# A change to a kernel

A Trainium2 kernel in Tile. Each change is traced through the code before it is run; then its result is given, and at the end why.

## The inputs

From the reference program:

~~~python
D_MODEL = 2048
BATCH = 1
SEQ = 256
DEPTH = 1
HEAD_DIM = 128
N_HEADS = D_MODEL // HEAD_DIM
N_KV_HEADS = 4
ROPE_DIM = HEAD_DIM // 4
ROPE_THETA = 500000.0
N_IDX_HEADS = 16
IDX_DIM = 64
IDX_ROPE_DIM = IDX_DIM // 4
TOPK_MAX = 256
Q_BLOCK = 128
D_RNN = (4 * D_MODEL // 3) // 256 * 256
LRU_BLOCKS = 16
LRU_BLOCK = D_RNN // LRU_BLOCKS
CONV_WIDTH = 4
LRU_C = 8.0
D_FF = (8 * D_MODEL // 3 + 255) // 256 * 256
LN_EPS = 1e-5
DN_ALPHA = (2.0 * DEPTH) ** 0.25
DN_BETA = (8.0 * DEPTH) ** -0.25
IN_WIDTHS = (N_HEADS * HEAD_DIM, N_KV_HEADS * HEAD_DIM, N_KV_HEADS * HEAD_DIM,
             N_IDX_HEADS * IDX_DIM, IDX_DIM, N_IDX_HEADS, D_RNN, D_RNN, 2 * D_MODEL)
IN_TOTAL = sum(IN_WIDTHS)
kernel_name = "hybrid_dsa_rglru_macaron_deepnorm"
_drawn_inputs = setup_inputs
def setup_inputs(seed: int = 0) -> dict:
    key = jax.random.key(seed)
    ks = jax.random.split(key, 24)
    f32 = jnp.float32
    L = DEPTH
    def nrm(k, shape, fan_in, mult=1.0):
        return jax.random.normal(k, shape, f32) * (fan_in ** -0.5) * mult
    def gain(k):
        return 1.0 + 0.02 * jax.random.normal(k, (L, D_MODEL), f32)
    def bias(k, n):
        return 0.02 * jax.random.normal(k, (L, n), f32)
    u = jax.random.uniform(ks[13], (L, D_RNN), f32, minval=0.9, maxval=0.999)
    s = u ** (1.0 / LRU_C)
    lru_lambda = jnp.log(s) - jnp.log1p(-s)
    return {
        "x": jax.random.normal(ks[0], (BATCH, SEQ, D_MODEL), f32),
        "positions": jnp.tile(jnp.arange(SEQ, dtype=jnp.int32)[None, :], (BATCH, 1)),
        "ffn1_w_in": nrm(ks[1], (L, D_MODEL, 2 * D_FF), D_MODEL),
        "ffn1_w_out": nrm(ks[2], (L, D_FF, D_MODEL), D_FF, DN_BETA),
        "ln1_g": gain(ks[3]),
        "ln1_b": bias(ks[4], D_MODEL),
        "w_in": nrm(ks[5], (L, D_MODEL, IN_TOTAL), D_MODEL),
        "conv_w": nrm(ks[6], (L, CONV_WIDTH, D_RNN), CONV_WIDTH),
        "conv_b": bias(ks[7], D_RNN),
        "lru_wa": nrm(ks[8], (L, LRU_BLOCKS, LRU_BLOCK, LRU_BLOCK), LRU_BLOCK),
        "lru_ba": bias(ks[9], D_RNN),
        "lru_wx": nrm(ks[10], (L, LRU_BLOCKS, LRU_BLOCK, LRU_BLOCK), LRU_BLOCK),
        "lru_bx": bias(ks[11], D_RNN),
        "lru_lambda": lru_lambda,
        "w_attn_branch": nrm(ks[12], (L, N_HEADS * HEAD_DIM, D_MODEL), N_HEADS * HEAD_DIM),
        "w_rnn_branch": nrm(ks[14], (L, D_RNN, D_MODEL), D_RNN),
        "w_out": nrm(ks[15], (L, D_MODEL, D_MODEL), D_MODEL, DN_BETA),
        "ln2_g": gain(ks[16]),
        "ln2_b": bias(ks[17], D_MODEL),
        "ffn2_w_in": nrm(ks[18], (L, D_MODEL, 2 * D_FF), D_MODEL),
        "ffn2_w_out": nrm(ks[19], (L, D_FF, D_MODEL), D_FF, DN_BETA),
        "ln3_g": gain(ks[20]),
        "ln3_b": bias(ks[21], D_MODEL),
    }
def setup_inputs(seed=0):
    import zlib
    import numpy as np
    out = dict(_drawn_inputs(seed))
    spreads = {}
    factors = {'ln1_g': 2.724,
     'conv_b': 4.052,
     'lru_ba': 45.345,
     'lru_bx': 34.224,
     'ln2_g': 2.877,
     'ln2_b': 2.797,
     'ln3_g': 8.268,
     'ln3_b': 7.957}
    for name, (base, spread) in spreads.items():
        noise = np.random.default_rng([zlib.crc32(name.encode()), seed]).standard_normal(out[name].shape)
        drawn = base * np.exp(spread * noise) if base else spread * noise
        out[name] = __import__('jax').numpy.asarray(drawn.astype(out[name].dtype))
    for name, factor in factors.items():
        out[name] = (out[name] * factor).astype(out[name].dtype)
    return out
~~~

## The kernel

This version passes the check below. Parts that the changes do not touch are left out, as marked.

~~~python
from collections import deque
from contextlib import ExitStack, nullcontext
import concourse.bass as bass
import concourse.tile as tile
from concourse import mybir
from concourse._compat import with_exitstack
F32 = mybir.dt.float32
F32R = mybir.dt.float32r
I32 = mybir.dt.int32
AF = mybir.ActivationFunctionType
OP = mybir.AluOpType
AX = mybir.AxisListType.X
P = 128
S = 256
D = 2048
FF = 5632
NK = D // P
NKF = FF // P
NB = 4
NBK = NKF // NB
NH = 16
NKV = 4
NIH = 16
RNN = 2560
NR = RNN // P
EPS = 1e-5
ALPHA = 2.0 ** 0.25
THETA = 500000.0
TOPK = 64
NEG = -1e30
TAKEN = -3e38
ATT_SCALE = 128.0 ** -0.5
WI_SCALE = 16.0 ** -0.5 * 64.0 ** -0.5
LRU_C = 8.0
GRP = 4
TPG = NR // GRP
LB = RNN // 16
LX = LB - P
COLS = {}
# ... lines 40 to 44 left out
NCOLS = _n
LAG = 2
PRE_PACE = 3.8, 4.8
PRE_WAIT = 0
PRE_OFF = 12
U_BUFS = 49
T_BUFS = 8
RAW_BUFS = 6
K0_BUFS = 4
K1_BUFS = 3
HL_BUFS = 5
AHEAD = 4
LOADS = 4
FORMS = ("p1q3", "p2", "q5p7", "q4p6")
QUADS = {f: f + "u" for f in FORMS}
LASTS = (None, QUADS[FORMS[-1]])
HOMES = {"P1": 0, "Q5": 1}
QUARTERS = {"P1": 0, "Q5": 1, "P6": 3, "P2": 2}
ORDER = (0, 1, 3, 2)
BEFORE = {"Q5": ("P1", 0, 1), "P6": ("Q5", 0, 3), "Q4": ("P2", 0, 2)}
SUMS = 2
PIECE = 1024
FAST = (1, 2, 3)
MADE = {1: (1,), **{n: (0, 3) for n in range(2, 7)}}
WGA, WAB, WRB, WO = (), (0, 1, 2, 3,), (0, 1, 2, 3,), (0, 1, 2,)
STEADY = ("o H P6 o Q3 P6 Q3 o P6 o Q3 P2 o P7 o P7 "
          "P7 P2 P2 c Q4 o Q4 h c Q4 h o h c h h c")
EARLY = ("c c c c c c c c c c c c c c c c",
         "P1 P1 Q5 Q5 P6 Q3 P6 Q3 o o P2 P7 o P7 o P2 c o c o c Q4 c Q4 c h c h c h c h h c h h")
FOUR = ("o H P6 o P6 Q3 P6 P6 o Q3 o P7 Q3 P7 o P7 Q3 P7 P2 o P2 Q4 h P2 o Q4 h h P2 o Q4 h h Q4 h h")
LAST = "o H o P6 Q3 P6 Q3 o o P6 Q3 P2 P7 P7 P7 P2 P2 c Q4 Q4 c Q4 c c o o"
def chunks(layer, n):
    if n == 0:
        return ()
    if n == 1:
        return FAST[:2]
    return (1, 0, 2, 3) if layer == 2 and len(MADE.get(n, ())) == 2 else FAST
def wide_plan(layer):
    def fast(n):
        return chunks(layer, n) if n < NBK else ()
    def group(n, *items):
        return [(n, f, fast(n)[i]) for f, i in items if i < len(fast(n))]
    def head(n):
        return group(n, *((f, i) for i in range(4) for f in ("P1", "Q5")))
    def steps(n):
        return LAST if n == NBK - 1 else EARLY[n] if n < 2 else FOUR if len(fast(n)) == 4 else STEADY
    plan = []
    for n in range(NBK):
        fill = [(n, "o", 0)]
        h = head(n + 1)[:-1]
        plain = [(n, "c", k) for k in range(NK) if k // 4 not in fast(n)]
        left = {}
        for f in steps(n).split():
            i = left[f] = left.get(f, -1) + 1
            plan += (fill if f == "o" else plain[i:i + 1] if f == "c" else h[i:i + 1] if f == "h"
                     else head(n)[-1:] if f == "H" else group(n, (f, i)))
    return plan
def mixed_plan(n, chunks, lead=None):
    plain = [("c", k) for q in range(n // 4) if q not in chunks for k in (4 * q, 4 * q + 2)]
    forms = [(f, q) for q in chunks for f in FORMS]
    lead = len(plain) - len(forms) if lead is None else lead
    plan, plain = plain[:lead], plain[lead:]
    for f in forms:
        plan += [f] + plain[:1]
        plain = plain[1:]
    return plan
MIXED = {"wG": {nb: mixed_plan(NK, (0,)) for nb in WGA},
# ... lines 112 to 114 left out
FILLS = [(n, nb, k) for n in range(NBK - 1) for nb in range(4 if n < NBK - 2 else 2) for k in (0, 2)]
PLANS = {layer: wide_plan(layer) for layer in (1, 2)}
for _layer, _plan in PLANS.items():
    _own = [p for p in _plan if p[1] != "o"]
    assert len(_plan) - len(_own) == len(FILLS)
    assert len(set(_own)) == len(_own)
    assert set(_own) == {(n, f, k) for n in range(NBK) for k in chunks(_layer, n) for f in ("P1", "P2", "Q3", "Q4", "Q5", "P6", "P7")} | {
        (n, "c", k) for n in range(NBK) for k in range(NK) if k // 4 not in chunks(_layer, n)}
FINAL = ((2, NKF - 2 * NB, NKF - NB), (0, NKF - NB, NKF), (1, NKF - NB, NKF), (2, NKF - NB, NKF),
         (3, NKF - 2 * NB, NKF))
LAG_T, LAG_T0 = 2, 5
LAG_LN = 3
WARM = 12
WARM_END = 13
PIECE = 1024
class Weights:
# ... lines 131 to 134 left out
        self.raw = {}
        self.made = {}
        self.time = 0.0
# ... lines 138 to 149 left out
    def key(self, i):
        ap, form = self.pieces[i]
        return id(ap) if form and not isinstance(form, tuple) else i
    def wide_form(self, form):
        return isinstance(form, tuple) and form[1] not in self.made
    def size(self, i):
        ap, form = self.pieces[i]
        return ap.shape[1] if not form else 512 if form == QUADS["p2"] else PIECE
    def home(self, j):
        if j is None:
            return self.pool.tile([P, PIECE], F32, name=f"raw{self.loaded}", tag="raw", bufs=RAW_BUFS)
        return self.fast_pool.tile([P, PIECE], F32, name=f"k{j}_{self.loaded}", tag=f"k{j}", bufs=(K0_BUFS, K1_BUFS)[j])
    def load_to(self, i):
        nc = self.nc
        while self.loaded <= min(i, len(self.pieces) - 1):
# ... lines 165 to 175 left out
            elif k not in self.raw:
# ... lines 177 to 179 left out
                elif n == S:
                    t = self.pool.tile([P, 3 * P], F32, name=f"raw{self.loaded}", tag="at", bufs=2)
                else:
                    t = self.pool.tile([P, PIECE], F32, name=f"raw{self.loaded}", tag="raw", bufs=RAW_BUFS)
# ... lines 184 to 193 left out
    def ahead(self, n=AHEAD):
        i = self.cur
        while n and i + 1 < len(self.pieces):
            i += 1
            n -= self.size(i) != S
        return i
    def add(self, q, i, j):
        v = self.quarter[q, i]
        self.nc.vector.tensor_tensor(v, v, self.quarter[q, j], op=OP.add)
    def sums_to(self, i):
        while self.added <= min(i, self.loaded - 1):
            form = self.pieces[self.added][1]
            if self.wide_form(form):
                f, q = form
                if f in BEFORE:
                    before, a, b = BEFORE[f]
                    if (before, q) not in self.done:
                        return
                    self.done.remove((before, q))
# ... lines 213 to 227 left out
        else:
            t = self.quarter.pop((q, 1 if form == "P7" else 0))
        return t
    def small(self, name):
        return self.pool.tile([P, 512], F32, name=name, tag="u", bufs=U_BUFS)
    def quads(self, k, form):
        v = self.nc.vector
        b = self.raw[k]
        if form == QUADS["p1q3"]:
            t = self.sums[k] = [self.small(f"wq{self.split}_{j}") for j in range(2)]
            for d, a in zip(t, (b[0], b[3])):
                v.tensor_tensor(d, a, b[1], op=OP.add)
            return b[0], b[3]
        t = self.sums[k]
        if form == QUADS["p2"]:
            v.tensor_tensor(b[1], t[1], b[0], op=OP.add)
            return b[2:3]
        if form == QUADS["q5p7"]:
            v.tensor_tensor(b[0], b[1], b[2], op=OP.add)
            return t
        del self.sums[k]
        return b[:2]
    def split_to(self, i, step=None):
        nc = self.nc
        step = step or self.step
        while self.split <= min(i, len(self.pieces) - 1):
            form = self.pieces[self.split][1]
            self.load_to(self.split)
            k = self.key(self.split)
            n = self.size(self.split)
            if n == S:
                h, l = (self.fast_pool.tile([P, S], F32R, name=f"{c}{self.split}", tag="t", bufs=T_BUFS) for c in ("wh", "wl"))
            else:
                h = self.pool.tile([P, PIECE], F32R, name=f"wh{self.split}", tag="wh", bufs=HL_BUFS)
                l = self.pool.tile([P, PIECE], F32R, name=f"wl{self.split}", tag="wl", bufs=HL_BUFS)
            if form in QUADS.values():
                parts = [(b, *(x[:, f * 512:(f + 1) * 512] for x in (h, l)))
                         for f, b in enumerate(self.quads(k, form))]
            elif form:
                src = self.wide(self.split, *form)
                parts = [(src, h, l)]
            else:
                parts = [tuple(x[:, q:min(n, q + step)] for x in (self.raw[k], h, l)) for q in range(0, n, step)]
            with self.urgent() if n == S else nullcontext():
                for src, hp, lp in parts:
                    nc.scalar.activation(hp, src, AF.Copy)
                    last = nc.vector.tensor_tensor(lp, src, hp, op=OP.subtract)
            if n != S:
                self.last = last
            self.hl[self.split] = (h, l)
            if self.wide_form(form):
                f, q = form
                if f == "Q3":
                    self.add(q, 1, 3)
                    self.quarter.pop((q, 3))
                self.done.add(form)
            elif form in LASTS:
                del self.raw[k]
            self.split += 1
    def near_quads(self):
        return any(form == QUADS[FORMS[0]] for _, form in self.pieces[max(0, self.loaded - 3):self.loaded + 2])
    def unit(self, n):
        if self.cur < 0 or self.off == self.size(self.cur):
            self.hl.pop(self.cur, None)
            self.cur += 1
            w = self.size(self.cur)
            self.time += 1.3 if w == S else w / PIECE * (1.3 if self.pieces[self.cur][1] else 2.6)
            self.off = 0
            self.load_to(self.ahead(AHEAD + LOADS))
            self.split_to(self.limit or self.ahead())
            self.sums_to(self.ahead(AHEAD + SUMS))
            self.on_piece()
        h, l = self.hl[self.cur]
        o = self.off
        self.off += n
        assert self.off <= self.size(self.cur)
        return h[:, o:o + n], l[:, o:o + n]
class Background:
    def __init__(self):
        self.lanes = {}
    def add(self, lane, gen, width=1):
        self.lanes.setdefault(lane, [deque(), [], width])[0].append(gen)
    def step(self):
        for lane in list(self.lanes):
            queue, active, width = self.lanes[lane]
            for g in list(active):
                if next(g, StopIteration) is StopIteration:
                    active.remove(g)
            if len(active) < width and queue:
                g = queue.popleft()
                if next(g, StopIteration) is not StopIteration:
                    active.append(g)
    def busy(self, lane):
        return lane in self.lanes and bool(self.lanes[lane][0] or self.lanes[lane][1])
    def drain(self, *lanes):
        while any(self.busy(l) for l in lanes):
            self.step()
class Lazy:
    def __init__(self, n, per, make, ahead=1):
        self.n, self.per, self.make, self.ahead = n, per, make, ahead
        self.tiles = []
        self.made = 0
        self.halves = None
    def __len__(self):
        return self.n
    def __getitem__(self, k):
        while self.made < min(self.n // self.per, k // self.per + 1 + self.ahead):
            self.tiles += self.make(self.made)
            self.made += 1
        return self.tiles[k]
@with_exitstack
def tile_layer(ctx, tc, x_fm, x_tm, pos, f1a, f1o, wA, wki, wB, wG, lru, lru_x, wab, wrb, wo, f2a, f2o,
               cols_d, ln1_g, ln1_b, ln2_g, ln2_b, ln3_g, ln3_b, out):
    nc = tc.nc
    pool = ctx.enter_context(tc.tile_pool(name="sb", bufs=1))
    dram = ctx.enter_context(tc.tile_pool(name="dr", bufs=1, space=bass.MemoryType.DRAM))
    psum = ctx.enter_context(tc.tile_pool(name="ps", bufs=1, space=bass.MemoryType.PSUM))
    ctx.enter_context(tc.manual_schedule(engines={mybir.EngineType.PE, mybir.EngineType.SP, mybir.EngineType.Pool}))
    V, A, T, G = nc.vector, nc.scalar, nc.tensor, nc.gpsimd
    count = [0]
    def name(s):
        count[0] += 1
        return f"{s}{count[0]}"
    def U(s="u", dt=F32):
        return pool.tile([P, 512], dt, name=name(s), tag="u", bufs=U_BUFS)
    def UHL(s):
        return U(s, F32R).rearrange("p (a t) -> p a t", a=2)
    def FM(s, dt=F32):
        return W.fast_pool.tile([P, 512], dt, name=name(s), tag="fm", bufs=4)
    def T1(s="t"):
        if W.last_pool:
            return FM(s)[:, :S]
        return W.fast_pool.tile([P, S], F32, name=name(s), tag="t", bufs=T_BUFS)
    def SM(n, s="s", dt=F32):
        return pool.tile([P, 32], dt, name=name(s), tag="sm", bufs=19)[:, :n]
    def C(shape, s, dt=F32):
        return pool.tile(shape, dt, name=s)
    def CB():
        return psum.tile([P, 512], F32, name=name("mm"), tag="mm", bufs=2)
    def OB():
        return psum.tile([P, 512], F32, name=name("ob"), tag="ob", bufs=2)
    turn = [0]
    def MM():
        turn[0] ^= 1
        return CB() if turn[0] else OB()
    def pair():
        turn[0] ^= 1
        return [CB(), CB()] if turn[0] else [OB(), OB()]
    def BP():
        return psum.tile([P, 512], F32, name=name("bp"), tag="bp", bufs=4)
    bg = Background()
    pieces = []
    made = {(2, n, k): {f: dram.tile([P, PIECE], F32, name=f"{f}_{n}_{k}", tag=f"{f}_{n}_{k}") for f in ("Q5", "P6", "P7", "Q4")}
            for n in MADE for k in MADE[n]}
    def plain(aps):
        for ap in aps:
            for o in range(0, ap.shape[1], PIECE):
                pieces.append((ap[:, o:min(ap.shape[1], o + PIECE)], None))
    def ffn_pieces(fa, fo, layer):
        fills = iter(FILLS)
        for n, f, k in PLANS[layer]:
            if f == "c":
                pieces.append((fa[n][:, k * PIECE:(k + 1) * PIECE], None))
# ... lines 391 to 394 left out
            else:
                o = k * 4 * PIECE + ORDER.index(QUARTERS.get(f, 0)) * PIECE
                if f == "Q3" and (layer, n, k) in made:
                    o = k * 4 * PIECE + ORDER.index(3) * PIECE
                ap = made.get((layer, n, k), {}).get(f)
                pieces.append((fa[n][:, o:o + PIECE] if ap is None else ap, (f, (layer, n, k))))
        for nb, k0, k1 in FINAL:
            plain([fo[nb][:, k0 * 512:k1 * 512]])
    def mixed(w, plan):
        ap = {}
        for f, k in plan:
            if f == "c":
                pieces.append((w[:, k * 512:k * 512 + PIECE], None))
            else:
                if k not in ap:
                    ap[k] = w[:, k * 2048:(k + 1) * 2048]
                pieces.append((ap[k], QUADS[f]))
    def blocks(key, w, order):
        for nb in order:
            if nb in MIXED[key]:
                mixed(w[nb], MIXED[key][nb])
            else:
                plain([w[nb]])
# ... lines 418 to 421 left out
    RX, RG = 0, NR
# ... lines 423 to 437 left out
    def on_piece():
        bg.step()
        pre.step()
    W = Weights(nc, pool, pieces, on_piece)
    W.made = made
    W.urgent = tc.high_priority
    fast_pool = ExitStack()
    W.fast_pool = fast_pool.enter_context(tc.tile_pool(name="f1", bufs=1))
# ... lines 446 to 448 left out
    def load_x_fm(k2):
        n = 256 if k2 == 0 else 512
        for o in range(0, 512, n):
            nc.sync.dma_start(xraw[k2][:, o:o + n], x_fm[:, k2 * 512 + o:k2 * 512 + o + n])
    def split_x(k2):
        r = []
        for c in range(2):
            src = xraw[k2][:, c * S:(c + 1) * S]
            hl = UHL("xs")
            A.activation(hl[:, 0], src, AF.Copy)
            V.tensor_tensor(hl[:, 1], src, hl[:, 0], op=OP.subtract)
            r.append(hl)
        return r
# ... lines 462 to 466 left out
    for _ in range(WARM):
# ... lines 468 to 479 left out
    def col(k, i):
        o, w = COLS[k]
        return cols[:, o + i:o + i + 1]
# ... lines 483 to 489 left out
    def first_consts():
        V.tensor_scalar(ident, jp, 0.0, None, op0=OP.is_equal)
        yield
    def mask():
        own = SM(1)
        G.iota(jp.rearrange("p (b h c) -> p b h c", h=2, c=4), pattern=[[8, P // 8], [1, 2], [2, 4]], base=0,
               channel_multiplier=0)
        V.tensor_copy(tri, jp)
        tmp = T1()[:, :P]
        V.tensor_tensor(tmp, tri, ident, op=OP.mult)
        V.tensor_reduce(own, tmp, axis=AX, op=OP.add)
        V.tensor_scalar(tri, tri, own, NEG, op0=OP.is_gt, op1=OP.mult)
        yield
# ... lines 503 to 584 left out
    xs.ahead = 2
    def later(gen, ins):
        while True:
            with tc.issue_after(ins):
                if next(gen, StopIteration) is StopIteration:
                    return
            yield
    def left(src, forms, k, new=None):
        s = U("sf")
        a = src.rearrange("p (k t c) -> p k t c", k=2, t=2)
        q = s.rearrange("p (f c) -> p f c", f=4)
        V.tensor_tensor(q[:, 0], a[:, 0, 1], a[:, 1, 1], op=OP.subtract)
        V.tensor_tensor(q[:, 2], a[:, 0, 1], a[:, 0, 0], op=OP.subtract)
        V.tensor_tensor(q[:, 1], a[:, 0, 0], q[:, 0], op=OP.subtract)
        V.tensor_tensor(q[:, 3], a[:, 1, 0], q[:, 1], op=OP.subtract)
        h, l = ((new or U)(n, F32R) for n in ("sh", "sl"))
        A.activation(h, s, AF.Copy)
        V.tensor_tensor(l, s, h, op=OP.subtract)
        forms[k] = h, l
    def left_x(forms):
        for _ in range(7):
            yield
        for q in FAST:
            for _ in range(16 if q == FAST[-1] else 0):
                yield
            for k in (2 * q, 2 * q + 1):
                left(xraw[k], forms, k)
                yield
# ... lines 613 to 615 left out
    Y = [[None] * 4 for _ in range(2)]
    def load_x():
        for _ in range(9):
            yield
        for nb in range(4):
            for t in range(2):
                Y[t][nb] = U("y")
                nc.sync.dma_start(Y[t][nb], x_tm[t * P:(t + 1) * P, nb * 512:(nb + 1) * 512])
            ready.add(nb)
            yield
    bg.add("y", load_x())
    def row(v, nb, s):
        t = U(s)
        G.dma_start(t, bass.AP(tensor=v.tensor, offset=v.offset + nb * 512, ap=[[0, P], [1, 512]]))
        return t
    ready = set()
    spilled = {}
    def residual(g, b, spill):
        ready.clear()
        for _ in range(4):
# ... lines 636 to 647 left out
        for nb in range(4 if spill else 0):
            for t in range(2):
                spilled[t, nb] = dram.tile([P, 512], F32, name=name("ys"), tag=f"ys{t}{nb}")
# ... lines 651 to 653 left out
    def unspill():
        for (t, nb), d in spilled.items():
            Y[t][nb] = U("y")
            G.dma_start(Y[t][nb], d)
# ... lines 658 to 660 left out
        for _ in range(PRE_WAIT):
            yield
        jobs = [(n, k, h) for n in sorted(MADE) for k in MADE[n] for h in range(2)]
        tiles = [U("pm") for _ in range(8)]
# ... lines 665 to 682 left out
    def turns(v):
        return v.rearrange("p (b h c) -> p b c h", h=2, c=4)
    def ordered(v):
        return v.rearrange("p (b c h) -> p b c h", h=2, c=4)
    def mmB(ps, x, w, first, last):
        T.matmul(ps, w[0], turns(x.rearrange("p a t -> p (a t)")), start=first, stop=False)
        T.matmul(ps[:, :S], w[1], turns(x[:, 0]), start=False, stop=last)
    def blockB(x):
        ps = MM()
        for k in range(len(x)):
            mmB(ps, x[k], W.unit(P), k == 0, k == len(x) - 1)
        return ps
    def three(ps, xh, xl, w, start, stop, seeded=False):
        h, l = (v.rearrange("p (a h c) -> p a c h", h=2, c=P) for v in w)
        T.matmul(ps, xh, h, start=start, stop=False, skip_group_check=seeded)
        T.matmul(ps, xh, l, start=False, stop=False, skip_group_check=seeded)
        T.matmul(ps, xl, h, start=False, stop=stop, skip_group_check=seeded)
    def tokens(ps, x, t, w, start, stop, seeded=False):
        h, l = x(t) if callable(x) else (x[:, i, t * P:(t + 1) * P] for i in range(2))
        three(ps, h, l, w, start, stop, seeded)
    def eager(x, ps):
        ln, x.halves = x.halves, None
        W.step = 512
        base = W.cur + 1
        W.limit = base + AHEAD
# ... lines 708 to 714 left out
        W.step = PIECE
# ... lines 716 to 719 left out
        W.limit = None
# ... lines 721 to 723 left out
        last = {f: i for i, (f, k) in enumerate(plan)}
# ... lines 725 to 742 left out
            def run(ps, op, start, stop):
                for r in range(2):
                    three(ps, *op(r), W.unit(S), start and r == 0, stop and r == 1)
# ... lines 746 to 757 left out
    def xop(x, q, i, t):
        def op(r):
            v = x[4 * q + 2 * r + i]
            return v[:, 0, t * P:(t + 1) * P], v[:, 1, t * P:(t + 1) * P]
        return op
    def sop(forms, q, i):
        return lambda r: tuple(v[:, i * P:(i + 1) * P] for v in forms[2 * q + r])
    def urgent(f, *args, **kw):
        with tc.high_priority():
            f(*args, **kw)
    def blocksW(x, forms, fill, done, layer):
        plan = PLANS[layer]
        last = {(n, f): i for i, (n, f, k) in enumerate(plan)}
# ... lines 771 to 778 left out
        def banks(t):
            if not c[t]:
                c[t] = [(CB, OB)[t]() for _ in range(2)]
            return c[t]
        def first(k, end):
            ws = [W.unit(512) for _ in range(2)]
            for t in range(2):
                for j in range(2):
                    tokens(banks(t)[j], x[k], t, ws[j], k == 0, k == NK - 1)
            for t in range(2 if end else 0):
                s = U("z")
                urgent(A.activation, s, c[t][0], AF.Silu)
                urgent(V.tensor_tensor, s, s, c[t][1], op=OP.mult)
                done(0, t, s)
        def plain(n, k, end):
            ws = [W.unit(512) for _ in range(2)]
            for t, j, b in ((0, 0, "B"), (0, 1, "D"), (1, 1, "A"), (1, 0, "E")):
                tokens(bank[n][b], x[k], t, ws[j], False, end, True)
# ... lines 797 to 854 left out
    def blockM(x, forms, plan, ps=None):
        ps = iter(ps or pair())
# ... lines 857 to 870 left out
    def column_block(x, forms, plan):
        if plan:
            return blockM(x, forms, plan)
        return [[p] for p in blockA(x)]
    def matched(d, ps):
        n = 512 // len(ps)
        return [(d[:, i * n:(i + 1) * n], p) for i, p in enumerate(ps)]
    def form_task(x, forms, k, new):
        f = U("f")
        for c in range(2):
            hl = x[2 * k + c]
            V.tensor_tensor(f[:, c * S:(c + 1) * S], hl[:, 0], hl[:, 1], op=OP.add)
        left(f, forms, k, new)
        yield
    def make_forms(x, new):
        forms = {}
        for k in range(2):
            bg.add("left", form_task(x, forms, k, new))
        return forms
    def blockA(x, ps=None, finish=None, lag=0, ln=None, banks=None):
        seeded = ps is not None
        ps = ps or banks or pair()
        n = len(x)
        def half(t, k, w):
            tokens(ps[t], x[k], t, w, k == 0 and not seeded, k == n - 1, seeded)
        k = 0
        if getattr(x, "halves", None):
            eager(x, lambda t: ps[t:t + 1])
            k = 8
        lead = 2 * lag
        ranges = [(k, k + 2) for k in range(k, n, 2)]
        if finish:
            ranges = ranges[:-lag] + [(n - lead, n)]
        for k0, k1 in ranges:
            if finish and k1 == n:
                W.step = 512
            ws = []
            for k in range(k0, k1):
                ws.append(W.unit(512))
                half(0, k, ws[-1])
            if finish and k1 == n:
                finish(ps)
            for k in range(k0, k1):
                if ln and k == n - 2:
                    ln.half(0)
                half(1, k, ws[k - k0])
        return ps
    def sumB(ps, s=None):
        t = T1()
        A.activation(t, ps[:, S:], AF.Copy)
        s = T1() if s is None else s
        V.tensor_tensor(s, ps[:, :S], t, op=OP.add)
        return s
    def slots(dst, src, sub):
        if sub is None:
            return A.activation(turns(dst), ordered(src), AF.Copy)
        return V.tensor_tensor(turns(dst), ordered(src), turns(sub), op=OP.subtract)
    def split(dst, f):
        A.activation(dst[:, 0], f, AF.Copy)
        V.tensor_tensor(dst[:, 1], f, dst[:, 0], op=OP.subtract)
    stats = {}
    def new_stats():
        stats["st"] = [pool.tile([P, 24], F32, name=name("st"), tag="st", bufs=2) for _ in range(2)]
    class Norm:
        last = False
        eps = 4.0 * EPS
        def chain(self, t):
            if t == 0:
                self.mv, self.r = [], []
            mv, ve, r = SM(2), SM(1), SM(1)
            V.bn_aggr(mv, stats["st"][t])
            V.tensor_scalar(ve, mv[:, 1:2], self.eps, None, op0=OP.add)
            G.tensor_tensor(r, ve, mhalf, op=OP.pow)
            self.mv.append(mv[:, 0:1])
            self.r.append(r)
    class InnerNorm(Norm):
        def __init__(self, gk, bk, g, b, forms=None, spill=False):
            self.spill = spill
            self.gk, self.bk, self.g, self.b = gk, bk, g, b
            self.hs = Lazy(NK, 4, self.block)
            self.forms = forms
            self.hs.halves = self
        def half(self, t):
            with tc.high_priority():
                self.emit(t)
        def emit(self, t):
            if t == 0:
                self.first = [UHL("hs") for _ in range(8)]
                self.f = [[U("f") for _ in range(2)] if self.forms is not None and nb in FAST else None
                          for nb in range(2)]
            for nb in range(2):
# ... lines 962 to 965 left out
                for j in range(4):
# ... lines 967 to 969 left out
                    h, l = (self.first[k][:, i, t * P:(t + 1) * P] for i in range(2))
                    src = ps[:, j * P:(j + 1) * P]
                    if j % 2:
                        V.tensor_scalar(f, src, col(self.gk, k), col(self.bk, k), op0=OP.mult, op1=OP.add)
                    else:
                        A.activation(f, src, AF.Identity, scale=col(self.gk, k), bias=col(self.bk, k))
                    A.activation(h, f, AF.Copy)
                    V.tensor_tensor(l, f, h, op=OP.subtract)
                if t == 1 and self.f[nb]:
                    for c2 in range(2):
                        bg.add("left", self.left(self.f[nb][c2], 2 * nb + c2))
            if t == 1:
                self.hs.tiles = self.first
                self.hs.made = 2
        def norm(self, nb, t):
            y = Y[t][nb]
            V.tensor_scalar(y, y, self.mv[t], self.r[t], op0=OP.subtract, op1=OP.mult)
        def out(self, k, hl, f, src):
            A.activation(f, src, AF.Identity, scale=col(self.gk, k), bias=col(self.bk, k))
            split(hl, f)
        def left(self, fs, k):
            for _ in range(16 if k == 6 else 1 if k > 2 else 2):
                yield
            left(fs, self.forms, k)
        def block(self, nb):
# ... lines 995 to 998 left out
            for c2 in range(2):
                ps = BP()
                for c in range(2):
                    for t in range(2):
                        T.transpose(ps[:, c * S + t * P:c * S + (t + 1) * P],
                                    Y[t][nb][:, (2 * c2 + c) * P:(2 * c2 + c + 1) * P], ident)
                fast = self.forms is not None and nb in FAST
                fs = U("f") if fast else None
                for c in range(2):
# ... lines 1008 to 1011 left out
                if fast:
                    bg.add("left", self.left(fs, 2 * nb + c2))
            if nb == 3:
                bg.add("main", residual(self.g, self.b, self.spill))
            return hs
    class OuterNorm(Norm):
        last = True
        def __init__(self, g, b):
            self.g, self.b = g, b
        def product(self, x, sums):
            rows = [(row(self.g, nb, "gr"), row(self.b, nb, "br")) for nb in range(3)]
            ps = sums()
            with tc.manual_schedule():
                n = len(x)
                ws = []
                for k in range(n):
# ... lines 1028 to 1030 left out
                for k in range(n):
                    tokens(ps[1], x[k], 1, ws[k], False, k == n - 1, True)
                self.turned(0)
                warm = BP()
                for _ in range(WARM_END):
                    T.matmul(warm[:, :P], ident, ident, start=True, stop=True)
                self.norm(1, ps[1], rows)
                self.turned(1)
        def norm(self, t, ps, rows):
            V.bn_stats(stats["st"][t][:, 18:24], ps)
            self.chain(t)
            mu, r = self.mv[t], self.r[t]
            def centered(nb):
                y = Y[t][nb]
                V.scalar_tensor_tensor(y, y, mu, rows[nb][0], op0=OP.subtract, op1=OP.mult)
# ... lines 1046 to 1050 left out
            for nb in range(3):
                y = Y[t][nb]
                V.scalar_tensor_tensor(y, y, r, rows[nb][1], op0=OP.mult, op1=OP.add)
                nc.sync.dma_start(out[t, nb], y)
                if nb == 0:
                    centered(2)
        def turned(self, t):
            ps = BP()
            for j in range(4):
                T.transpose(ps[:, j * P:(j + 1) * P], Y[t][3][:, j * P:(j + 1) * P], ident)
            o = U("o")
            for j in range(4):
                d, c = o[:, j * P:(j + 1) * P], ps[:, j * P:(j + 1) * P]
                A.activation(d, c, AF.Identity, scale=col("ln3_g", j), bias=col("ln3_b", j))
            nc.sync.dma_start(out[t, 3], o)
    def summed(nb, ps):
        for t in range(2):
            y = Y[t][nb]
            for d, p in matched(y, ps[t]):
                V.scalar_tensor_tensor(d, d, 2.0, p, op0=OP.mult, op1=OP.add)
            V.bn_stats(stats["st"][t][:, nb * 6:nb * 6 + 6], y)
    def opened(last):
        for t in range(2):
            A.activation(last[t], Y[t][3], AF.Copy, scale=2.0)
        return last
    def columns(x, forms):
        n = len(x)
        turn[0] = 0
        for nb in range(3):
            banks = pair()
            if nb == 2:
                last = opened(pair())
            plan = MIXED["wo"].get(nb)
            if plan:
                ps = blockM(x, forms, plan, banks)
            else:
                for k in range(n):
                    w = W.unit(512)
                    for t in range(2):
                        tokens(banks[t], x[k], t, w, k == 0, k == n - 1)
                ps = [[p] for p in banks]
            summed(nb, ps)
        return last
    def out_product(x, ln, ps):
        def end(t):
            with tc.high_priority():
                V.bn_stats(stats["st"][t][:, 18:24], ps[t])
                ln.chain(t)
            A.activation(Y[t][3], ps[t], AF.Copy)
        blockA(x, ps, lambda ps: end(0), LAG_LN, ln)
        end(1)
    def ffn(x, forms, ln, layer, scale=1.0):
        g = [[None, None] for _ in range(NBK)]
        def turned(n, t, z, lag):
            for _ in range(lag):
                yield
            ps = BP()
            for k in range(NB):
                T.transpose(ps[:, k * P:(k + 1) * P], z[:, k * P:(k + 1) * P], ident)
            h, l = U("gh", F32R), U("gl", F32R)
            urgent(A.activation, h, ps, AF.Copy)
            urgent(V.tensor_tensor, l, ps, h, op=OP.subtract)
            g[n][t] = h, l
        def G(n, k):
            return lambda t: tuple(v[:, k * P:(k + 1) * P] for v in g[n][t])
        fills = deque(FILLS)
        open_ps = []
        def seed():
            s, nb, _ = fills[0]
            open_ps[:] = OB(), OB()
            assert nb in ready
            for t in range(2):
                A.activation(open_ps[t], Y[t][nb], AF.Copy, scale=2.0 if s else 2.0 * scale)
        def fill():
            if not open_ps:
                seed()
            s, nb, k0 = fills.popleft()
            for k in (k0, k0 + 1):
                w = W.unit(512)
                for t in range(2):
                    tokens(open_ps[t], G(s, k), t, w, False, k == NB - 1, True)
            if k0 + 2 == NB:
                for t in range(2):
                    A.activation(Y[t][nb], open_ps[t], AF.Copy, scale=0.5)
                open_ps.clear()
                if fills:
                    seed()
        blocksW(x, forms, fill, lambda n, t, z: bg.add("gate", turned(n, t, z, LAG_T if n else LAG_T0), 2), layer)
        new_stats()
        turn[0] = 1
        final = [G(NBK - 1, k) for k in range(NB)]
        before = [G(NBK - 2, k) for k in range(NB)]
        def add(ps, x, first, stop):
            for k, v in enumerate(x):
                w = W.unit(512)
                for t in range(2):
                    tokens(ps[t], v, t, w, first and k == 0, stop and k == NB - 1)
        def sums():
            ps2 = [OB(), OB()]
            add(ps2, before, True, False)
            bg.drain("gate")
            ps = [CB(), CB()]
            add(ps, final, True, True)
            summed(0, [[p] for p in ps])
            ps = [BP(), BP()]
            add(ps, final, True, True)
            summed(1, [[p] for p in ps])
            last = opened([CB(), CB()])
            add(ps2, final, False, True)
            summed(2, [[p] for p in ps2])
            return last
        if ln.last:
            ln.product(before + final, sums)
        else:
            bg.add("main", later(angles(), W.last.ins))
            out_product(before + final, ln, sums())
    ln = InnerNorm("ln1_g", "ln1_b", ln1_g, ln1_b, spill=True)
    ffn(xs, xf, ln, 1, ALPHA)
    pre.add("pre", presums())
    hs = ln.hs
    fast_pool.close()
    mixer = ExitStack()
    mpool = W.fast_pool = mixer.enter_context(tc.tile_pool(name="mx", bufs=1))
    def QG(s, dt=F32):
        return mpool.tile([P, 512], dt, name=name(s), tag="qg", bufs=6)
    def GA(s, dt=F32):
        return mpool.tile([P, 512], dt, name=name(s), tag="ga", bufs=8)
    qT, kT, v, qiT = [None] * 8, [None] * 2, [None] * 2, [None] * 4
    kiT = C([P, S], "kiT")
    wi = C([P, 2, NIH], "wi")
    bias, score = (pool.tile([P, 3 * P], F32, name=n, tag="at", bufs=2) for n in ("bias", "score"))
    score = [score[:, :P], score[:, P:]]
    def rope(vw, half, c, s):
# ... lines 1184 to 1189 left out
        sb = s[:, None, :].to_broadcast([P, nh, half])
        V.tensor_tensor(a, t1, cb, op=OP.mult)
        V.tensor_tensor(b, t2, sb, op=OP.mult)
        V.tensor_tensor(d, t2, cb, op=OP.mult)
        V.tensor_tensor(e, t1, sb, op=OP.mult)
        V.tensor_tensor(t1, a, b, op=OP.subtract)
        V.tensor_tensor(t2, d, e, op=OP.add)
    def idx_tab(tab, t):
        return tab[:, t].rearrange("p (a b) -> p a b", b=2)[:, :, 0]
    def heads_T(stg, dst, d0, half, new=U):
        for t in range(2):
# ... lines 1201 to 1205 left out
            yield
        if half == 8 and not d0:
            yield
        for c2 in range(2):
# ... lines 1210 to 1215 left out
            u = new("hT")
            A.activation(u, ps, AF.Copy)
            dst[d0 + c2] = u
        yield
    def stage(ps):
        r = []
        for t in range(2):
            u = U("stg")
            A.activation(u, ps[t], AF.Copy)
            r.append(u)
        return r
    def ki_task(s):
        ps = BP()
# ... lines 1229 to 1232 left out
        for t in range(2):
            A.activation(k2[:, t * P:t * P + 64], ps[:, t * P:t * P + 64], AF.Copy)
            V.tensor_scalar(wi[:, t], ps[:, t * P + 64:t * P + 80], WI_SCALE, None, op0=OP.mult)
        for t in range(2):
# ... lines 1237 to 1239 left out
        ps = BP()
        for t in range(2):
            T.transpose(ps[:, t * P:(t + 1) * P], k2[:, t * P:(t + 1) * P], ident)
        yield
        A.activation(kiT, ps[:, :S], AF.Copy)
    def indexer(t):
        nk = (t + 1) * P
        sc = score[t]
        for u in range(4):
# ... lines 1249 to 1265 left out
            for h in range(4 * u, 4 * u + 4):
                w = wi[:, t, h:h + 1]
                src = rls[h % 2][:, (h // 2 % 2) * S:(h // 2 % 2) * S + nk]
                if h == 0:
                    V.tensor_scalar(sc, src, w, None, op0=OP.mult)
                else:
                    V.scalar_tensor_tensor(sc, src, w, sc, op0=OP.mult, op1=OP.add)
        yield
        V.tensor_tensor(sc[:, t * P:], sc[:, t * P:], tri, op=OP.add)
# ... lines 1275 to 1287 left out
    def head(h):
        g = h // (NH // NKV)
        while len(done) < 2 or kT[1] is None or v[1] is None or qT[h // 2] is None:
            yield
        q = qT[h // 2][:, (h % 2) * S:(h % 2 + 1) * S]
        k = kT[g // 2][:, (g % 2) * S:(g % 2 + 1) * S]
        ps = BP()
# ... lines 1295 to 1312 left out
        ps = BP()
# ... lines 1314 to 1316 left out
        e = h % 2
        if h // 2 not in pair_T:
            pair_T[h // 2] = [U("pT", F32R) for _ in range(3)]
        ph, pl, pe = pair_T[h // 2]
        def queries(v):
            return v.rearrange("p (t e c) -> p t e c", t=2, e=2)[:, :, e]
        src = ps[:, :S].rearrange("p (t c) -> p t c", t=2)
        eh, el = pe[:, e * P:(e + 1) * P], pe[:, S + e * P:S + (e + 1) * P]
        A.activation(queries(ph), src, AF.Copy)
        A.activation(eh, ps[:, S:3 * P], AF.Copy)
        V.tensor_tensor(queries(pl), src, queries(ph), op=OP.subtract)
        V.tensor_tensor(el, ps[:, S:3 * P], eh, op=OP.subtract)
        yield
# ... lines 1330 to 1332 left out
        ps = BP()
# ... lines 1334 to 1340 left out
        for e in range(2):
            hl = UHL("ya")
            d, r = (a.rearrange("p (t c) -> p t c", t=2) for a in (hl[:, 0], hl[:, 1]))
            src = ps.rearrange("p (t e c) -> p t e c", t=2, e=2)[:, :, e]
            A.activation(d, src, AF.Copy)
            V.tensor_tensor(r, src, d, op=OP.subtract)
            ya[h // 2 * 2 + e] = hl
    for h in range(NH):
        bg.add("head", head(h), 3)
    for b in a_order:
        if b is None:
            bg.add("main", later(mask(), W.last.ins))
            bg.add("main", later(gate_consts(), W.last.ins))
            ki = T1()
            slots(ki, sumB(blockB(hs)), None)
            bg.add("rope", ki_task(ki))
            for t in range(2):
                bg.add("rope", indexer(t))
            continue
        ps = blockA(hs)
# ... lines 1361 to 1374 left out
    ga, forms = [], None
# ... lines 1376 to 1379 left out
        ps = column_block(hs, forms, MIXED["wG"].get(nb))
# ... lines 1381 to 1385 left out
    forms = make_forms(ya, QG) if WAB else None
    for nb in range(4):
        ps = column_block(ya, forms, MIXED["wab"].get(nb))
# ... lines 1389 to 1422 left out
    def thirds(x, w):
        h, l = turns(x[:, 0]), turns(x[:, 1])
        return (w[0], h), (w[0], l), (w[1], h)
    def corners(x):
        banks = [BP() for _ in range(4)]
        for gate in range(2):
            w = W.unit(P)
            for n, (a, b) in enumerate(thirds(x, w)):
                for r, ps in enumerate(banks):
                    p = slice(r * LX, (r + 1) * LX)
                    T.matmul(ps[:, gate * S:(gate + 1) * S], a[p], b[p], start=not (gate or n), stop=False)
        return banks
    def squares(ps, x):
        for gate in range(2):
            for n, (a, b) in enumerate(thirds(x, W.unit(P))):
                T.matmul(ps[:, gate * S:(gate + 1) * S], a, b, start=False, stop=gate == 1 and n == 2)
    def diagonals(ps, x, w):
        for gate in range(2):
            T.matmul(ps[:, gate * S:(gate + 1) * S], w[:, (2 + gate) * P:(3 + gate) * P], x, start=not gate, stop=False)
    def strips(ps, tiles, w):
        for gate in range(2):
            for n, x in enumerate(tiles):
                o = (gate * 4 + n) * LX
                T.matmul(ps[n * LX:(n + 1) * LX, gate * S:(gate + 1) * S], w[:, o:o + LX], x, start=False,
                         stop=gate == 1)
    def lru_gates(i, ps):
        vw = U("vw")
        n = len(tiles) % 2
        if not n:
            pairs.append(QG("tt"))
        t = pairs[-1][:, n * S:(n + 1) * S]
        r = vw[:, S:]
        A.activation(r, ps[:, :S], AF.Tanh, scale=0.5, bias=hba[:, i:i + 1])
        A.activation(t, ps[:, S:], AF.Tanh, scale=0.5, bias=hbx[:, i:i + 1])
        last = A.activation(vw[:, :S], r, AF.Tanh, scale=sp2[:, i:i + 1], bias=sp2[:, i:i + 1])
        tiles.append((i, xgs[i], vw, t))
        return last
    gr = []
    def gates(nb, banks=None):
        ps = blockA(hs, banks=banks)
        gr.append([(QG if nb < 3 else U)("gr") for _ in range(2)])
        for t in range(2):
            A.activation(gr[nb][t], ps[t], AF.Tanh, scale=0.5)
    xgs, xcs, tiles, lxs, pairs = {}, {}, [], [], []
# ... lines 1467 to 1519 left out
        for _ in range(4):
# ... lines 1521 to 1532 left out
    forms, mforms = make_forms(yr, U) if WRB else None, None
# ... lines 1534 to 1536 left out
        ps = column_block(yr, forms, MIXED["wrb"].get(nb))
# ... lines 1538 to 1553 left out
    W.fast_pool = ctx.enter_context(tc.tile_pool(name="f2", bufs=1))
    W.last_pool = True
    def delayed(n, gen):
        for _ in range(n):
            yield
        yield from gen
# ... lines 1560 to 1562 left out
def _layout(x, positions, ffn1_w_in, ffn1_w_out, ln1_g, ln1_b, w_in, conv_w, conv_b, lru_wa, lru_ba,
# ... lines 1564 to 1566 left out
    def c(a):
        return np.ascontiguousarray(a)
    def f_in(w, layer):
        w = c(w.reshape(NK, P, 2, NBK, 2, P, 2).transpose(3, 1, 0, 2, 4, 6, 5)).reshape(NBK, P, NK * PIECE)
        for n, f, q in PLANS[layer]:
            if f == "P1":
                v = w[n, :, q * 4 * PIECE:(q + 1) * 4 * PIECE]
                v[:] = v.reshape(P, 2, 4, 512)[:, :, list(ORDER)].transpose(0, 2, 1, 3).reshape(P, 4 * PIECE)
        return w
    def f_out(w):
        return c(w.reshape(NKF, P, 4, 2, P, 2).transpose(2, 1, 0, 3, 5, 4)).reshape(4, P, NKF * 512)
    def a_blocks(w):
        nk, n = w.shape[0] // P, w.shape[1] // 512
        return c(w.reshape(nk, P, n, 2, P, 2).transpose(2, 1, 0, 3, 5, 4)).reshape(n, P, nk * 512)
    def b_blocks(w):
        nk, n = w.shape[0] // P, w.shape[1] // P
        v = w.reshape(nk, P, n, P).transpose(2, 0, 1, 3).reshape(nk * n // 16, 16, P, P)
        return c(v.transpose(0, 2, 1, 3)).reshape(nk * n // 16, P, 2048)
    def quartered(key, w):
        for nb, plan in MIXED[key].items():
            for q in {k for f, k in plan if f in FORMS}:
                v = w[nb, :, q * 2048:(q + 1) * 2048]
                v[:] = c(v.reshape(P, 2, 4, 256).transpose(0, 2, 1, 3)).reshape(P, 2048)
        return w
    def slots(a):
        return c(a.reshape(S // 8, 4, 2, -1).transpose(0, 2, 1, 3)).reshape(S, -1)
# ... lines 1593 to 1596 left out
    def regrouped(a):
        v = a.reshape(*a.shape[:-1], GRP, 4, LB)
        n = a.shape[:-1] + (GRP, 4 * LX), a.shape[:-1] + (GRP, 4 * P)
        return np.concatenate([v[..., P:].reshape(n[0]), v[..., :P].reshape(n[1])], axis=-1).reshape(a.shape)
# ... lines 1601 to 1613 left out
    def pc(vec, n):
        return vec.reshape(n, P).T
# ... lines 1616 to 1628 left out
def kernel(**inputs):
# ... lines 1630 to 1634 left out
    args = [nc.dram_tensor(k, a.shape, mybir.dt.from_np(a.dtype), kind="ExternalInput").ap()
            for k, a in arrays.items()]
    args.append(nc.dram_tensor("out", (2, 4, P, 512), F32, kind="ExternalOutput").ap())
# ... lines 1638 to 1645 left out
~~~

## The check

Each version is built for the chip and then run in the instruction-level simulator with its race detector on. The run must end, and the outputs must be finite and agree with the reference within bounds. A version can fail by a data race, a semaphore race, a deadlock, NaN or inf, wrong values, a read of memory that it has not written, or a refusal by the build. The simulator fills memory that was never written with NaN and refuses most reads of bytes that still belong to an earlier tile. Tile gives a tile its slot at its first write; tiles of one tag take their slots in the order in which the code first writes them, while other ready work may be reordered; a deadlock over slots is found when the kernel is built.

## Change 1, to the kernel above

~~~diff
--- before.py
+++ after.py
@@ -270,10 +270,10 @@
                 parts = [tuple(x[:, q:min(n, q + step)] for x in (self.raw[k], h, l)) for q in range(0, n, step)]
             with self.urgent() if n == S else nullcontext():
                 for src, hp, lp in parts:
-                    nc.scalar.activation(hp, src, AF.Copy)
+                    act = nc.scalar.activation(hp, src, AF.Copy)
                     last = nc.vector.tensor_tensor(lp, src, hp, op=OP.subtract)
             if n != S:
-                self.last = last
+                self.last, self.last_act = last, act.ins
             self.hl[self.split] = (h, l)
             if self.wide_form(form):
                 f, q = form
@@ -1096,9 +1096,15 @@
             with tc.high_priority():
                 V.bn_stats(stats["st"][t][:, 18:24], ps[t])
                 ln.chain(t)
-            A.activation(Y[t][3], ps[t], AF.Copy)
+        def keep(t):
+            for _ in range(2 * t):
+                yield
+            with tc.issue_after(W.last_act):
+                A.activation(Y[t][3], ps[t], AF.Copy)
         blockA(x, ps, lambda ps: end(0), LAG_LN, ln)
         end(1)
+        for t in range(2):
+            bg.add(f"keep{t}", keep(t))
     def ffn(x, forms, ln, layer, scale=1.0):
         g = [[None, None] for _ in range(NBK)]
         def turned(n, t, z, lag):
@@ -1135,7 +1141,7 @@
                 open_ps.clear()
                 if fills:
                     seed()
-        blocksW(x, forms, fill, lambda n, t, z: bg.add("gate", turned(n, t, z, LAG_T if n else LAG_T0), 2), layer)
+        blocksW(x, forms, fill, lambda n, t, z: bg.add("gate", turned(n, t, z, LAG_T0 if not n else LAG_T + (len(chunks(layer, n)) == 4)), 2), layer)
         new_stats()
         turn[0] = 1
         final = [G(NBK - 1, k) for k in range(NB)]
~~~

### Trace

1. The diff, hunk by hunk.
- `split_to`: the return of `nc.scalar.activation(hp, src, AF.Copy)` is kept; `self.last_act` gets `act.ins`. No buffer changes.
- `out_product`: the copy `A.activation(Y[t][3], ps[t], AF.Copy)` leaves `end(t)` and becomes generator `keep(t)`, in lanes `keep0` and `keep1`, traced under `tc.issue_after(W.last_act)`. It touches PSUM `ps[t]` (tag `mm` or `ob`) and SBUF `Y[t][3]` (tag `u`).
- `ffn`: the lag of `turned` becomes 5 for n = 0, 3 where `len(chunks(layer, n)) == 4`, else 2. It moves a `bp` tile and the `u` tiles `gh`, `gl`.

2. New names. `act` is assigned in the same loop as `last`, and every piece has at least one part, so it is bound. `self.last` holds the wrapper and is used as `W.last.ins` in `later(angles(), W.last.ins)`; `last_act` already holds `.ins`, so `issue_after(W.last_act)` gets the same kind of object. Many 1024-column pieces are split before the first `out_product`, so the attribute exists. The edge is ACT to ACT, and the operands of the copy are unchanged: fp32 PSUM in, fp32 SBUF out, legal for ScalarE.

3. When does `keep` run? `bg.step` calls `next` once per `on_piece`. `keep(0)` has `range(0)`, so its copy is traced on step 1 and it ends. `keep(1)` yields on steps 1 and 2 and copies on step 3. Nothing is left half run: `StopIteration` comes in the same `next` as the copy.

4. Does anything read `Y[t][3]` before step 3? The removed copy was its only producer here. `emit` loops `for nb in range(2)`. `Lazy.__getitem__` makes block 3 only when `k // 4 + 2` reaches 4, so at k = 8; k = 4..7 makes block 2. In `blockA(hs)`, after `eager`, `k = 8`, and `ws.append(W.unit(512))` precedes `half(0, 8, ...)`. Eight earlier k at 512 columns are four pieces of 1024, so at least four steps have passed. In `blocksW` each k takes two units, one piece, so k = 8 comes later still. `residual` is added only after block 3. The bodies of `eager`, `emit` and `block` are partly unseen; block 2, made at k = 4, is asked for only after `eager` has taken its four pieces, and that supports this order too. The reads follow the copies in trace order, so Tile orders them.

5. Could `Y[t][3]` be rebound first? `keep` looks it up when it runs. `unspill` replaces `Y[t][nb]` for spilled tiles, but spilling belongs to `residual`, added after block 3 of ln1. By then both copies are traced. The right tile is meant.

6. Does the first call hold banks that the PE needs? `last = opened([CB(), CB()])`, so `ps` is the `mm` pair. `turn[0] = 1` was set after `blocksW`; the next `pair()` flips to 0 and returns `[OB(), OB()]`, whose former user `ps2` was read by `summed(2, ...)`. The first product after `out_product` thus avoids the kept banks. The next `mm` tiles come after that whole product, long after step 3.

7. The second call is harder. In `columns`, `turn[0] = 0`: nb 0 gets CB, nb 1 OB, nb 2 CB, and `opened(pair())` gets OB. FFN2 then uses `banks(t)`: `(CB, OB)[t]` twice. Row t = 0 gets CB; row t = 1 gets both `ob` slots, held by `ps[0]` and `ps[1]` until both copies finish. Would the PE, kept in written order, wait at t = 1 for a copy that itself waits for later PE work?

8. Follow the edge. `eager` sets `base = W.cur + 1` and `W.limit = base + AHEAD`. With that limit, `split_to(self.limit or self.ahead())` goes to base + 4 on the first unit and no further. So on steps 1 to 3 under the limit, `W.last_act` is the split of piece base + 4. `wh` and `wl` have five slots each: base..base+4 need only the slot of piece base - 1, the last piece of `out_product`. Its matmuls precede every FFN2 matmul on the PE. The chain copy, split, matmuls of base - 1 ends without a cycle. The later t = 1 write waits for the copies and proceeds.

9. That rests on `eager` reaching three pieces before the limit clears. Were the limit cleared at cur = base + 2, the newest split would be base + 6 and would need the slot of base + 1, whose t = 1 matmuls come after the OB write. The printed limit holds five pieces and `blockA` resumes at k = 8, four pieces on, which covers step 3. For FFN2 its body is not printed; the same limit serves it, and no printed line shows fewer pieces. The suspicion does not become a finding.

10. Is the PSUM reuse itself safe? The Trainium skill's PSUM page says that two engines on one bank and quadrant at once raise a collision. The ACT reads and DVE `bn_stats` of `ps[t]` share one tensor, and a later tile cannot take the slot until all accessors are done; the semaphores are Tile's. Removing the copy from `end` removes no hand-written wait.

11. Third hunk. `chunks` is the module function; no local in `ffn` shadows it. Its length is 4 only for layer 2 with `MADE[n]` of length 2, n = 2..6. The generator now finishes on the fourth `next` instead of the third.

12. Is `g[n][t]` set before `fill` reads it? There are 8 fills per n up to n = 8. `EARLY[1]` holds six `o`; `FOUR` and `STEADY` hold eight each. Group 2 uses fills 6..13 and group 3 uses 14..21, so s = 2 begins at fill 16, the third `o` of group 3. In `FOUR` that is piece 9 (`o H P6 o P6 Q3 P6 P6 o`); group 7, `STEADY`, gives piece 8. With width 2 and one start per step, two generators at lag 3 finish on steps 4 and 5 after being queued. Group 5 is the same as group 3. Ample margin, even if `done` fires at the end of the group.

13. Slots for the later `turned`: it takes one of four `bp` tiles and writes it by PE transposes. If the next group had taken all four by then, the PE would wait for itself. How `bank[n]` is filled is in left-out lines. Lag 5 at n = 0 already passes, though its successor differs. No printed line shows a conflict; `z` living one piece longer costs at most two `u` tiles out of 49 for that time.

14. Weighing. Order of data, names and operands close on printed lines. The riskiest access is the PE's first write of FFN2's first `ob` pair against the delayed `keep(1)`; `W.limit = base + AHEAD` with `HL_BUFS = 5` closes it. What remains is a slot deadlock through unseen parts of `eager` or the wide plan's banks. The forecast is that the version passes, with deadlock as the runner-up.

Verdict before the run: it passes the check (chance of passing: 77 in 100).

### Result

The version passed the check.

## Why change 1 passed

A near version deadlocked:

~~~text
DeadlockException: Deadlock detected!
Tile wh712_15749 (needed by I-15751, InstActivation from kernel.py::273) is waiting for a slot of tag 'wh' of pool 'sb' (bufs=5); all of that tag's slots are held by wh707_15516, wh708_15534, wh709_15548, wh710_15562, wh711_15664.
Tile ob1070_15742 (needed by I-15746, InstMatmult from kernel.py::697) is waiting for a slot of tag 'ob' of pool 'ps' (bufs=2); all of that tag's slots are held by ob1033_15241, ob1069_15741.
[cut]
~~~

From that version to this one:

~~~diff
--- before.py
+++ after.py
@@ -1098,5 +1098,5 @@
                 ln.chain(t)
         def keep(t):
-            for _ in range(3 * t):
+            for _ in range(2 * t):
                 yield
             with tc.issue_after(W.last_act):
@@ -1105,5 +1105,5 @@
         end(1)
         for t in range(2):
-            bg.add("keep", keep(t))
+            bg.add(f"keep{t}", keep(t))
     def ffn(x, forms, ln, layer, scale=1.0):
         g = [[None, None] for _ in range(NBK)]
~~~

The place that could most easily have broken is the release of the old `ob` bank `ps[1]`. FFN2's `banks(t)` asks for two `ob` tiles at t = 1, while `keep(1)` still has to read that bank. Its copy is tied by `tc.issue_after(W.last_act)` to the newest piece split when it is traced.

What keeps it right is `for _ in range(2 * t)` with a lane of its own, `f"keep{t}"`. `keep(1)` yields on steps 1 and 2 and copies on step 3. There, as the trace reads `eager` (most of its body is not printed), `W.limit = base + AHEAD` still holds splits to base + 4, five pieces for `HL_BUFS = 5`. The edge then asks only for the slot of piece base - 1, whose matmuls come earlier on the PE.

In the near version both generators share lane "keep" of width 1, and `step` starts one per call. `keep(0)` ends on step 1; `keep(1)` starts on step 2, yields three times and copies on step 5. The message fits an edge to a split at or past `wh712`. That split waits for a slot of `wh707` to `wh711`, whose matmuls wait for `ob1070`, and `ob1070` waits for `ob1033`, likely `ps[1]`, which only the delayed copy frees. The rule is a cycle over slots, from the code and the message.

On a chip. No chip run of this version is shown, and a pass in the simulator leaves that open.

The trace in hindsight. Steps 7 to 9 decided it: they named the `ob` pair against `keep(1)`, the edge to the newest split and the five `wh` slots, which is the cycle that the near version's message shows. Recounted: `keep(1)` copies on step 3; base..base+4 is five pieces; eight fills stand in `FOUR`, with the third `o` at piece 9. Step 9 rested on the unprinted body of `eager`, and step 13 on unprinted uses of `bp`; the pass settles both for this build. The near message also suggests that the limit no longer held at step 5.

To carry over. When a copy that frees a PSUM bank is delayed and ordered behind the newest weight split, count the step on which it is traced, lane width included. Check that this split needs no slot whose release waits for the same bank.
